# A change to a kernel

A Trainium2 kernel in Tile for eight cores. Each change is traced through the code before it is run; then its result is given, and at the end why.

## The inputs

From the reference program:

~~~python
D_MODEL = 1024
BATCH = 1
SEQ = 1024
DEPTH = 2
N_META = 16
D_CONV = 512
CONV_A_WIDTH = 3
DN_HEADS = 4
DN_HEAD_DIM = 128
DN_DIM = DN_HEADS * DN_HEAD_DIM
DN_CONV_WIDTH = 4
DN_CHUNK = 64
D_MIX = D_CONV + DN_DIM
IN_DIM = 3 * D_CONV + 4 * DN_DIM + 2 * DN_HEADS
SWA_HEADS = 16
SWA_KV_HEADS = 4
SWA_HEAD_DIM = 64
SWA_WINDOW = 128
SWA_BLOCK = 128
D_FF = 2816
FFN_CONV_WIDTH = 3
EPS = 1e-6
N_EVEN = (DEPTH + 1) // 2
N_ODD = DEPTH // 2
kernel_name = "hybrid_shortconv_gdn_swa_convffn_meta"
_drawn_inputs = setup_float32
def setup_float32(seed: int = 0) -> dict:
    key = jax.random.key(0)
    ks = jax.random.split(key, 24)
    nrm = lambda k, s, scale: jax.random.normal(k, s, jnp.float32) * scale
    gain = lambda k, s: 1.0 + 0.05 * jax.random.normal(k, s, jnp.float32)
    dt = jnp.exp(jax.random.uniform(ks[7], (N_EVEN, DN_HEADS), jnp.float32, np.log(1e-3), np.log(1e-1)))
    return {
        "x": nrm(ks[0], (BATCH, SEQ, D_MODEL), 1.0),
        "meta_tokens": nrm(ks[1], (N_META, D_MODEL), 1.0),
        "attn_norm_w": gain(ks[2], (DEPTH, D_MODEL)),
        "ffn_norm_w": gain(ks[3], (DEPTH, D_MODEL)),
        "mix_w_in": nrm(ks[4], (N_EVEN, D_MODEL, IN_DIM), D_MODEL ** -0.5),
        "conv_a_w": nrm(ks[5], (N_EVEN, CONV_A_WIDTH, D_CONV), CONV_A_WIDTH ** -0.5),
        "dn_conv_w": nrm(ks[6], (N_EVEN, DN_CONV_WIDTH, 3 * DN_DIM), DN_CONV_WIDTH ** -0.5),
        "dn_a_log": jnp.log(jax.random.uniform(ks[8], (N_EVEN, DN_HEADS), jnp.float32, 1.0, 16.0)),
        "dn_dt_bias": dt + jnp.log(-jnp.expm1(-dt)),
        "dn_norm_w": gain(ks[9], (N_EVEN, DN_HEAD_DIM)),
        "mix_w_out": nrm(ks[10], (N_EVEN, D_MIX, D_MODEL), D_MIX ** -0.5),
        "swa_wq": nrm(ks[11], (N_ODD, D_MODEL, SWA_HEADS * SWA_HEAD_DIM), D_MODEL ** -0.5),
        "swa_wk": nrm(ks[12], (N_ODD, D_MODEL, SWA_KV_HEADS * SWA_HEAD_DIM), D_MODEL ** -0.5),
        "swa_wv": nrm(ks[13], (N_ODD, D_MODEL, SWA_KV_HEADS * SWA_HEAD_DIM), D_MODEL ** -0.5),
        "swa_q_norm_w": gain(ks[14], (N_ODD, SWA_HEAD_DIM)),
        "swa_k_norm_w": gain(ks[15], (N_ODD, SWA_HEAD_DIM)),
        "swa_sinks": nrm(ks[16], (N_ODD, SWA_HEADS), 0.5),
        "swa_wo": nrm(ks[17], (N_ODD, SWA_HEADS * SWA_HEAD_DIM, D_MODEL), (SWA_HEADS * SWA_HEAD_DIM) ** -0.5),
        "ffn_w_up": nrm(ks[18], (DEPTH, D_MODEL, 2 * D_FF), D_MODEL ** -0.5),
        "ffn_conv_w": nrm(ks[19], (DEPTH, FFN_CONV_WIDTH, D_FF), FFN_CONV_WIDTH ** -0.5),
        "ffn_w_down": nrm(ks[20], (DEPTH, D_FF, D_MODEL), D_FF ** -0.5),
    }
def setup_float32(seed=0):
    import zlib
    import numpy as np
    out = dict(_drawn_inputs(seed))
    spreads = {}
    factors = {'swa_q_norm_w': 8.0, 'swa_k_norm_w': 8.0, 'swa_sinks': 8.0}
    for name, (base, spread) in spreads.items():
        noise = np.random.default_rng([zlib.crc32(name.encode()), seed]).standard_normal(out[name].shape)
        drawn = base * np.exp(spread * noise) if base else spread * noise
        out[name] = __import__('jax').numpy.asarray(drawn.astype(out[name].dtype))
    for name, factor in factors.items():
        out[name] = (out[name] * factor).astype(out[name].dtype)
    return out
def setup_inputs():
    return {k: jnp.asarray(v).astype(jnp.bfloat16) for k, v in setup_float32(0).items()}
~~~

## The kernel

This version passes the check below. Parts that the changes do not touch are left out, as marked.

~~~python
import numpy as np
import ml_dtypes
from concourse import mybir, bass
from concourse.libnrt import PhysicalAddress, get_dma_mask_from_physical, logical_to_physical_core_id
from concourse.kernels.custom_comms.operand import DstId, remote_transfer
BF = mybir.dt.bfloat16
F16 = mybir.dt.float16
F32 = mybir.dt.float32
AF = mybir.ActivationFunctionType
OP = mybir.AluOpType
GROUPS = [list(range(8))]
EPS = 1e-6
T = 520
C = 104
NCH = 5
HALO0 = 10
W0 = T + HALO0
HF = 8
EXT = 144
KW = 247
CAXES = ("core_b", "hbm")
NEG = -1e30
TW = (312, 208)
TO = (0, 312)
def input_shard_spec():
    return {
        "conv_a_w": (None, None, CAXES),
        "dn_a_log": (None, CAXES),
        "dn_dt_bias": (None, CAXES),
        "mix_w_out": (None, None, CAXES),
        "swa_wq": (None, None, CAXES),
        "swa_wk": (None, None, CAXES),
        "swa_wv": (None, None, CAXES),
        "swa_sinks": (None, CAXES),
        "swa_wo": (None, None, CAXES),
        "ffn_conv_w": (None, None, CAXES),
        "ffn_w_down": (None, CAXES, None),
    }
def _tables():
    bf = ml_dtypes.bfloat16
    ident = np.eye(128, dtype=bf)
    j = np.arange(C)[:, None]
    i = np.arange(C)[None, :]
    incl = (j <= i).astype(bf)
    strict = (j < i).astype(bf)
    lv = []
    for b in (1, 2, 4, 8, 16, 32, 64):
        lv.append(((i // (2 * b) == j // (2 * b)) & ((i // b) % 2 == 1) & ((j // b) % 2 == 0)).astype(bf))
    cm = np.zeros((128, 9, C), dtype=bf)
    for n, m in enumerate([incl, strict] + lv):
        cm[:C, n] = m
    triu = np.zeros((128, 2, C), dtype=np.float32)
    triu[:C, 0] = (j <= i)
    triu[:C, 1] = np.eye(C)
    blk = np.zeros((128, 128), dtype=bf)
    blk[:64, :64] = 1
    blk[64:, 64:] = 1
    consts = np.concatenate([ident, blk, np.ones((128, 128), bf), cm.reshape(128, -1)], axis=1)
    am = np.full((8, C, NCH, KW), NEG, dtype=np.float32)
    for r in range(8):
        s = r // 4
        for t in range(NCH):
            q = T * s + C * t + np.arange(C)[:, None]
            kk = T * s + C * t - 127 + np.arange(231)[None, :]
            ok = (kk >= 16) & (q - kk >= 0) & (q - kk < 128)
            am[r, :, t, :231][ok] = 0.0
            mk = np.arange(16)[None, :]
            okm = mk <= q
            am[r, :, t, 231:][okm] = 0.0
    am = am.astype(bf).reshape(8 * C, NCH * KW)
    sm = np.zeros((8, 128, 2), dtype=np.float32)
    sm[4:, :, 0] = 1.0
    sm[:4, :, 1] = 1.0
    sel = np.zeros((8, 8, 2, 128), dtype=np.float32)
    for r in range(8):
        for q in range(8):
            sel[r, q, int(q // 4 != r // 4)] = 1.0
    return consts, triu, am, sm.reshape(8 * 128, 2), sel.reshape(64, 256)
def _send(tc, cc, sem, plan):
    for arm in tc.SwitchCoreId([mybir.EngineType.Pool], n=512):
        base = arm.logical - arm.logical % 8
        me = arm.logical % 8
        taken = 0
        trs = []
        todo = plan(me)
        order = sorted(range(len(todo)), key=lambda q: (todo[q][0] // 4 == me // 4))
        for q in order:
            dr, ne, src, dst = todo[q]
            pd = logical_to_physical_core_id((base + dr) % 128, arm.node_id_4 & 1, trn_type="TRN2")
            free = get_dma_mask_from_physical(arm.pa.phys, pd) & ~taken
            es = [e for e in range(16) if free >> e & 1][:ne]
            assert len(es) == ne, (me, dr, hex(free))
            m = sum(1 << e for e in es)
            taken |= m
            pa = PhysicalAddress.from_phys(pd)
            trs.append(remote_transfer(dst_ids=[DstId(rid=pa.rid, pnc=pa.pnc)], dma_engine_mask=m,
                                       remote_sem=sem.sem, src=src, dst=dst))
        if trs:
            cc.remote_dma_fused(trs)
def kernel(tc, ins, outs):
    nc = tc.nc
    consts_np, triu_np, am_np, sm_np, sel_np = _tables()
    d_const = nc.inline_tensor(consts_np, name="k_const")
    d_triu = nc.inline_tensor(triu_np.reshape(128, -1), name="k_triu")
    d_am = nc.inline_tensor(am_np, name="k_am")
    d_sm = nc.inline_tensor(sm_np, name="k_sm")
    d_sel = nc.inline_tensor(sel_np, name="k_sel")
    pid = nc.sync.partition_id()
    cc_ = pid % 4
    ss_ = pid // 4
    with tc.sbuf_pool(name="sb", bufs=1) as sb, tc.psum_pool(name="pp", bufs=1) as pp:
        stack = [sb]
        opened = {}
        def push(name):
            cm_ = tc.sbuf_pool(name=name, bufs=1, reuse_waits="tile")
            opened[name] = cm_
            stack.append(cm_.__enter__())
        def pop(name):
            stack.pop()
            opened[name].__exit__(None, None, None)
        def st(name, shape, dt=F16, **kw):
            return stack[-1].tile(shape, dt, name=name, **kw)
        def P2(name="p2"):
            return pp.tile([128, 2, 512], F32, name=name, tag="p2", bufs=3)
        def P1(name="p1", dt=F32):
            return pp.tile([128, 512 if dt == F32 else 1024], dt, name=name, tag="p1", bufs=2)
        rS = st("rS", [128, 128])
        rBig = st("rBig", [128, 22 * T], BF)
        rYa = rBig[:, 0:4 * T].rearrange("p (c t) -> p c t", c=4)
        rYp = [rBig[:, 4 * T:4 * T + 4 * TW[0]].bitcast(F16).rearrange("p (c t) -> p c t", c=4),
               rBig[:, 4 * T + 4 * TW[0]:8 * T].bitcast(F16).rearrange("p (c t) -> p c t", c=4)]
        rR0 = rBig[:, 8 * T:14 * T].rearrange("p (j m t) -> p j m t", j=3, m=2)
        o1 = 14 * T + 8 * TW[0]
        rOp = [rBig[:, 14 * T:o1].bitcast(F16).rearrange("p (c i t) -> p c i t", c=4, i=2),
               rBig[:, o1:22 * T].bitcast(F16).rearrange("p (c i t) -> p c i t", c=4, i=2)]
        rF = rBig[0:C, 0:8 * NCH * 256].rearrange("p (r n f) -> p r n f", r=8, n=NCH)
        hx = [st(f"hx{n}", [128, 2, 4, T]) for n in range(2)]
        hx.append(hx[0])
        hq = [st(f"hq{n}", [8, T], F32) for n in range(3)]
        hext_n = [HF, EXT, HF]
        he = [st(f"he{n}", [128, 4, 2, hext_n[n]]) for n in range(3)]
        rR1 = st("rR1", [128, 3, 2, T], BF)
        rR = [rR0, rR1[:]]
        res = st("res", [128, 2, T], F32)
        id16 = st("id16", [128, 128])
        con = st("con", [128, 3 * 128 + 9 * C], BF)
        tri = st("tri", [128, 2, C], F32)
        sm = st("sm", [128, 2], F32)
        NR = 70
        pr = st("pr", [NR, 128], BF)
        pr2 = st("pr2", [NR, 128], BF)
        nc.gpsimd.memset(pr2[:], 0.0)
        prm = st("prm", [128, NR], F32)
        gsc = st("gsc", [C, 2], BF)
        snk = st("snk", [C, 4], BF)
        wout = st("wout", [128, 4, 2, 256], BF)
        wup = [st("wup0", [128, 8, 2, 704], BF), None]
        wdn = [st("wdn0", [128, 6, 4, 256], BF), None]
        sel = st("sel", [8, 2, 128], F32)
        mhalf = st("mhalf", [128, 1], F32)
        nc.gpsimd.memset(mhalf[:], -0.5)
        epc = st("epc", [128, 2], F32)
        nc.gpsimd.memset(epc[:, 0:1], EPS)
        nc.gpsimd.memset(epc[:, 1:2], 4 * EPS)
        push("pA0")
        hnT = st("hnT", [128, 8, W0])
        win = st("win", [128, 8, 7, 128], BF)
        wba = st("wba", [128, 8, 2], BF)
        dgc = st("dgc", [128, 15, 128], BF)
        xr = st("xr", [106, 5, 256], BF)
        fAr = st("fAr", [26, 256], BF)
        fBr = st("fBr", [26, 256], BF)
        nc.gpsimd.memset(fAr[:], 0.0)
        push("pA1")
        x = ins["x"][0]
        meta = ins["meta_tokens"]
        dma = nc.sync.dma_start
        xt = st("xt", [106, 5, 1024], BF)
        fA = st("fA", [26, 1024], BF)
        fB = st("fB", [26, 1024], BF)
        nc.vector.memset(fA[:], 0.0)
        xc = bass.ds(cc_ * 256, 256)
        dma(out=xt[:, 1, :], in_=x[bass.ds(ss_ * 520 + 80, 106), :])
        dma(out=xt[:, 2, :], in_=x[bass.ds(ss_ * 520 + 186, 106), :])
# ... lines 185 to 195 left out
        def load_win(g):
            dma(out=win[:, :, g, :], in_=wiv[:, :, g, bass.ds(cc_ * 128, 128)])
# ... lines 198 to 231 left out
        for l in range(2):
            for tp in range(3):
                r0 = 32 + 18 * l + 6 * tp
                sd(out=pr2[r0:r0 + 5, :], in_=ins["ffn_conv_w"][l, tp, 0:640].rearrange("(k p) -> k p", p=128))
                sd(out=pr2[r0 + 5:r0 + 6, 0:64], in_=ins["ffn_conv_w"][l, tp:tp + 1, 640:704])
        sd(out=snk[:], in_=ins["swa_sinks"][0:1, :].broadcast_to([C, 4]))
        def load_ffn(l):
            v = ins["ffn_w_up"][l].rearrange("(k p) (g f) -> p k g f", p=128, g=2)
            for k in range(8):
                dma(out=wup[l][:, k], in_=v[:, k, :, bass.ds(cc_ * 704, 704)])
            for q in range(4):
                col = ((pid + (1 + q)) % 4) * 256
                dma(out=wdn[l][:, 0:5, q, :],
                    in_=ins["ffn_w_down"][l, 0:640, bass.ds(col, 256)].rearrange("(k p) d -> p k d", p=128))
                dma(out=wdn[l][0:64, 5, q, :], in_=ins["ffn_w_down"][l, 640:704, bass.ds(col, 256)])
        load_ffn(0)
        with tc.collective(
            replica_groups=GROUPS,
            shared_outs=[rS[:], rBig[:], rR1[:]] + [t[:] for t in hx[:2] + hq + he],
            sems=24,
        ) as cc:
            sems = list(cc.sems)
            def ag(src, dst_of, n_eng=4):
                return lambda r: [(4 * (r // 4) + j, n_eng, src, dst_of(r % 4)) for j in range(4)]
            V, A, PE, G = nc.vector, nc.scalar, nc.tensor, nc.gpsimd
            def rsq(o, i, scale, eps):
                e = {EPS: 0, 4 * EPS: 1}[eps]
                A.activation(o, i, AF.Sqrt, scale=scale, bias=epc[0:o.shape[0], e:e + 1])
                V.reciprocal(o, o)
            V.tensor_scalar(out=fB[:], in0=fB[:], scalar1=sm[0:26, 0:1], scalar2=None, op0=OP.mult)
            V.scalar_tensor_tensor(out=xt[0:26, 0, :], in0=fA[:], scalar=sm[0:26, 1:2], in1=fB[:], op0=OP.mult, op1=OP.add)
            V.tensor_copy(id16[:], ident)
            ptp = P1("ptp", BF)
            PE.transpose(ptp[:, 0:8], pr[0:8, :], ident[0:8, 0:8])
            V.tensor_copy(prm[:, 0:8], ptp[:, 0:8])
            ssq0 = st("ssq0", [106, 5], F32)
            junk = st("junk", [128, 1024])
            rs0 = st("rs0", [106, 5], F32)
            xn = st("xn", [106, 5, 1024])
            for t in (1, 2, 3, 4, 0):
                A.activation(junk[0:106, :], xt[:, t, :], AF.Square, accum_out=ssq0[:, t:t + 1])
                V.tensor_scalar(out=rs0[:, t:t + 1], in0=ssq0[:, t:t + 1], scalar1=1.0 / 1024, scalar2=EPS, op0=OP.mult, op1=OP.add)
# ... lines 274 to 283 left out
            def proj(g):
                p = P2(f"pj{g}")
                for hf in range(2):
                    for k in range(8):
                        PE.matmul(p[:, hf, 0:265], lhsT=win[:, k, g, :], rhs=hnT[:, k, 265 * hf:265 * hf + 265],
                                  start=(k == 0), stop=(k == 7))
                return p
# ... lines 291 to 296 left out
            def conv(src, q0, taps):
                p = P2("pcv")
                for hf in range(2):
                    for tp in range(taps):
                        o = HALO0 - (taps - 1) + tp + 260 * hf
                        PE.matmul(p[:, hf, 0:260], lhsT=dgc[:, q0 + tp, :], rhs=src[:, o:o + 260],
                                  start=(tp == 0), stop=(tp == taps - 1))
                return p
            def v2(ap):
                return ap.rearrange("p (a b) -> p a b", a=2)
            def silu2(p, name, dt=F16):
                th = st(name + "_th", [128, T], F32, tag="th", bufs=2)
                A.activation(v2(th[:]), p[:, :, 0:260], AF.Tanh, scale=0.5)
                y = st(name, [128, T], dt)
                V.scalar_tensor_tensor(out=v2(y[:]), in0=v2(th[:]), scalar=1.0, in1=p[:, :, 0:260], op0=OP.add, op1=OP.mult)
                return y
# ... lines 313 to 339 left out
            SL = [(n // 3, n % 3) for n in range(NCH)]
            BK = [(0, 0, 3), (1, 3, 2)]
            def slot(p, n, w=C, rows=128):
                b, q = SL[n]
                return p[0:rows, b, w * q:w * q + w]
            def bank(p, b, cnt, w=C, rows=128):
                return p[0:rows, b, 0:w * cnt].rearrange("p (n c) -> p n c", n=cnt)
# ... lines 347 to 362 left out
            DT = st("DT", [C, NCH, C], F32)
# ... lines 364 to 394 left out
            AT = st("AT", [C, NCH, C])
# ... lines 396 to 402 left out
            Y = st("Y0", [C, NCH, C], tag="invY", bufs=2)
            V.tensor_tensor(out=Y[:], in0=idb.broadcast_to([C, NCH, C]), in1=ATm[:, 0], op=OP.subtract)
            X = st("X0", [C, NCH, C], tag="invX", bufs=2)
# ... lines 406 to 411 left out
            for q in range(1, 7):
                pP = P2("pP")
                R = st(f"R{q}", [C, NCH, C], tag="invR", bufs=2)
# ... lines 415 to 425 left out
                if q < 6:
# ... lines 427 to 432 left out
                    X = Xn
                Y = Yn
# ... lines 435 to 450 left out
            QK = st("QK", [C, NCH, C])
# ... lines 452 to 456 left out
            for pr_ in ((0, 1), (2, 3), (4,)):
                pu = P1("pu")
                for q, n in enumerate(pr_):
                    PE.matmul(pu[0:C, 256 * q:256 * q + 256], lhsT=Y[:, n, :], rhs=vk[:, n, :], start=True, stop=True)
                A.activation(uw[:, pr_[0]:pr_[-1] + 1, :].rearrange("p a b -> p (a b)"), pu[0:C, 0:256 * len(pr_)], AF.Copy)
            MT = st("MT", [128, NCH, 128])
            pm = P2("pm")
            for n in range(1, NCH):
                PE.matmul(slot(pm, n, w=128), lhsT=uw[:, n, 128:256], rhs=kd[:, n, :], start=True, stop=True)
            for n in range(1, NCH):
                V.scalar_tensor_tensor(out=MT[:, n, :], in0=ident, scalar=edr[:, n, C - 1:C], in1=slot(pm, n, w=128),
                                       op0=OP.mult, op1=OP.subtract)
            SP = st("SP", [128, NCH + 1, 256])
            V.tensor_copy(SP[:, 0, 128:256], ident)
            p0 = P1("ps0")
            PE.matmul(p0[:, 0:128], lhsT=kd[:, 0, :], rhs=uw[:, 0, 0:128], start=True, stop=True)
            PE.matmul(p0[:, 128:256], lhsT=kd[:, 0, :], rhs=uw[:, 0, 128:256], start=True, stop=True)
            A.activation(SP[:, 1, 0:128], p0[:, 0:128], AF.Copy)
            V.scalar_tensor_tensor(out=SP[:, 1, 128:256], in0=ident, scalar=edr[:, 0, C - 1:C], in1=p0[:, 128:256],
                                   op0=OP.mult, op1=OP.subtract)
            for n in range(1, NCH):
                pS = P1("pS")
                PE.matmul(pS[:, 0:128], lhsT=kd[:, n, :], rhs=uw[:, n, 0:128], start=True, stop=False)
                PE.matmul(pS[:, 0:128], lhsT=MT[:, n, :], rhs=SP[:, n, 0:128], start=False, stop=True)
                if n < NCH - 1:
                    PE.matmul(pS[:, 128:256], lhsT=MT[:, n, :], rhs=SP[:, n, 128:256], start=True, stop=True)
                    V.tensor_copy(SP[:, n + 1, :], pS[:, 0:256])
                else:
                    V.tensor_copy(SP[:, n + 1, 0:128], pS[:, 0:128])
            _send(tc, cc, sems[0], lambda r: [((r + 4) % 8, 8, SP[:, NCH, 0:128], rS[:])])
            cc.wait_inc(sems[0], 8, acquire=[rS[:]])
            gi = st("gi", [128, W0])
            pg = proj(0)
            A.activation(v2(gi[:]), pg[:, :, 0:265], AF.Copy)
            pg = proj(2)
            gh = st("gh", [128, W0])
            V.tensor_tensor(out=v2(gh[:]), in0=v2(gi[:]), in1=pg[:, :, 0:265], op=OP.mult)
            pca = conv(gh, 12, 3)
            ca = st("ca", [128, T])
            A.activation(v2(ca[:]), pca[:, :, 0:260], AF.Copy)
            def proj_main(g):
                p = P2(f"pj{g}")
                for hf in range(2):
                    for k in range(8):
                        PE.matmul(p[:, hf, 0:260], lhsT=win[:, k, g, :], rhs=hnT[:, k, HALO0 + 260 * hf:HALO0 + 260 * hf + 260],
                                  start=(k == 0), stop=(k == 7))
                return p
            pg = proj_main(1)
            ya = st("ya", [128, T], BF)
            V.tensor_tensor(out=v2(ya[:]), in0=v2(ca[:]), in1=pg[:, :, 0:260], op=OP.mult)
            _send(tc, cc, sems[1], ag(ya[:], lambda c: rYa[:, c]))
            cc.wait_inc(sems[1], 16, acquire=[rYa])
            pz = proj_main(6)
            z2 = silu2(pz, "z2")
            hw = st("hw", [128, 1], F32)
            V.tensor_scalar(out=hw[:], in0=prm[:, 29:30], scalar1=0.5, scalar2=None, op0=OP.mult)
            V.tensor_scalar(out=z2[:], in0=z2[:], scalar1=hw[:], scalar2=None, op0=OP.mult)
            ptp = P1("ptp2", BF)
            PE.transpose(ptp[:, 0:NR], pr2[:], ident[0:NR, 0:NR])
            V.tensor_copy(prm[:, 8:14], ptp[:, 8:14])
            V.tensor_copy(prm[:, 30:NR], ptp[:, 30:NR])
            V.tensor_scalar(out=prm[:, 30:31], in0=prm[:, 30:31], scalar1=0.125, scalar2=None, op0=OP.mult)
            V.tensor_scalar(out=fBr[:], in0=fBr[:], scalar1=sm[0:26, 0:1], scalar2=None, op0=OP.mult)
            V.scalar_tensor_tensor(out=xr[0:26, 0, :], in0=fAr[:], scalar=sm[0:26, 1:2], in1=fBr[:], op0=OP.mult, op1=OP.add)
            for i in range(2):
                p = P1("prs", BF)
                for t in range(5):
                    PE.transpose(p[:, 106 * t:106 * t + 106], xr[:, t, 128 * i:128 * i + 128], ident[0:106, 0:106])
                A.activation(res[:, i, :], p[:, HALO0:W0], AF.Copy)
            pG = P2("pG")
            for n in range(NCH):
                PE.matmul(slot(pG, n), lhsT=uw[:, n, 128:256], rhs=QK[:, n, :], start=True, stop=True)
            GT = st("GT", [128, NCH, C])
# ... lines 530 to 532 left out
            for n in range(NCH):
                PE.matmul(slot(pR, n), lhsT=SP[:, n, 128:256], rhs=GT[:, n, :], start=True, stop=True)
            RT = st("RT", [128, NCH, C])
            for b, f, cnt in BK:
                A.activation(RT[:, f:f + cnt], bank(pR, b, cnt), AF.Copy)
            sA = st("sA", [128, 128])
            V.tensor_scalar(out=sA[:], in0=rS[:], scalar1=sm[:, 0:1], scalar2=None, op0=OP.mult)
            pO = P2("pO")
            for n in range(NCH):
                PE.matmul(slot(pO, n), lhsT=uw[:, n, 0:128], rhs=QK[:, n, :], start=True, stop=False)
                if n > 0:
                    PE.matmul(slot(pO, n), lhsT=SP[:, n, 0:128], rhs=GT[:, n, :], start=False, stop=False)
                PE.matmul(slot(pO, n), lhsT=sA[:], rhs=RT[:, n, :], start=False, stop=True)
            z3 = z2[:].rearrange("p (n c) -> p n c", n=NCH)
            for b, f, cnt in BK:
                osq = st("osq", [128, 3, C], BF, tag="osq", bufs=2)
                A.activation(osq[:, 0:cnt], bank(pO, b, cnt), AF.Square)
                pn = P1("pno")
                PE.matmul(pn[:, 0:C * cnt], lhsT=ones, rhs=osq[:, 0:cnt].rearrange("p n c -> p (n c)"), start=True, stop=True)
                orn = st("orn", [128, 3, C], F32, tag="orn", bufs=2)
                yb = st(f"yb{b}", [128, cnt, C])
                rsq(orn[:, 0:cnt].rearrange("p n c -> p (n c)"), pn[:, 0:C * cnt], 1.0 / 128, EPS)
                V.tensor_tensor(out=orn[:, 0:cnt], in0=orn[:, 0:cnt], in1=z3[:, f:f + cnt], op=OP.mult)
                V.tensor_tensor(out=yb[:], in0=orn[:, 0:cnt], in1=bank(pO, b, cnt), op=OP.mult)
                _send(tc, cc, sems[2 + b], ag(yb[:].rearrange("p a b -> p (a b)"), lambda c, b=b: rYp[b][:, c]))
                cc.wait_inc(sems[2 + b], 16, acquire=[rYp[b]])
            pop("pA2")
            pop("pA0")
            push("pB")
            wq = st("wq", [128, 8, 256], BF)
            dma(out=wq[:], in_=ins["swa_wq"][0].rearrange("(k p) f -> p k f", p=128))
            wkk = st("wkk", [128, 8, 128], BF)
            dma(out=wkk[:, :, 0:64], in_=ins["swa_wk"][0].rearrange("(k p) f -> p k f", p=128))
            dma(out=wkk[:, :, 64:128], in_=ins["swa_wk"][0].rearrange("(k p) f -> p k f", p=128))
            wv = st("wv", [128, 8, 64], BF)
            dma(out=wv[:], in_=ins["swa_wv"][0].rearrange("(k p) f -> p k f", p=128))
            amt = st("amt", [C, NCH, KW], BF)
            dma(out=amt[:].rearrange("p a b -> p (a b)"), in_=d_am[bass.ds(pid * C, C), :])
            wo = st("wo", [128, 4, 2, 256], BF)
            dma(out=wo[:].rearrange("p c i d -> p (c i) d"), in_=ins["swa_wo"][0].rearrange("(k p) d -> p k d", p=128))
            wup[1] = st("wup1", [128, 8, 2, 704], BF)
            wdn[1] = st("wdn1", [128, 6, 4, 256], BF)
            load_ffn(1)
            def out_proj(wt, groups):
                ps = [P2(f"po{m}") for m in range(2)]
# ... lines 578 to 582 left out
                for g in groups:
                    for m in range(2):
                        for (b, c, i, ap) in g:
                            PE.matmul(ps[m][:, b, 0:TW[b]], lhsT=wt[:, c, i, 128 * m:128 * m + 128], rhs=ap,
                                      start=(cnt[m][b] == 0), stop=(cnt[m][b] == tot[b] - 1))
                            cnt[m][b] += 1
                return ps
            hq_tiles = {}
            def residual_and_gather(idx, ps, tw, wcol, sg):
                to = (0, tw[0])
                n = hext_n[idx]
                hs = st(f"hs{idx}", [128, 2, T], tag="hs", bufs=2)
                sq = st(f"hsq{idx}", [128, 2, T], BF, tag="hsq")
                ex_ = st(f"hse{idx}", [128, 2, n])
                for m in range(2):
                    for b in range(2):
                        sl = slice(to[b], to[b] + tw[b])
                        V.tensor_tensor(out=res[:, m, sl], in0=res[:, m, sl], in1=ps[m][:, b, 0:tw[b]], op=OP.add)
                    V.tensor_scalar(out=hs[:, m, :], in0=res[:, m, :], scalar1=prm[:, wcol + m:wcol + m + 1], scalar2=None, op0=OP.mult)
                    _send(tc, cc, sg[m], ag(hs[:, m, :], lambda c, m=m: hx[idx][:, m, c]))
                    cc.wait_inc(sg[m], 16, acquire=[hx[idx][:, m]])
                    A.activation(sq[:, m, :], res[:, m, :], AF.Square)
                if n == HF:
                    V.tensor_copy(ex_[:], hs[:, :, T - HF:T])
                else:
                    V.tensor_copy(ex_[:, :, 0:16], hs[:, :, 0:16])
                    V.tensor_copy(ex_[:, :, 16:n], hs[:, :, T - 128:T])
                row = st(f"row{idx}", [1, T], F32, tag="row")
                for hf in range(2):
                    pq = P1("pq")
                    for m in range(2):
                        PE.matmul(pq[0:1, 0:260], lhsT=ones[:, 0:1], rhs=sq[:, m, 260 * hf:260 * hf + 260],
                                  start=(m == 0), stop=(m == 1))
                    A.activation(row[:, 260 * hf:260 * hf + 260], pq[0:1, 0:260], AF.Copy)
                def plan(r):
                    return ([(j, 1, row[:], hq[idx][r:r + 1, :]) for j in range(8)]
                            + [(4 * (1 - r // 4) + j, 1, ex_[:], he[idx][:, r % 4]) for j in range(4)])
                _send(tc, cc, sg[2], plan)
                cc.wait_inc(sg[2], 12, acquire=[hq[idx][:], he[idx][:]])
                rbc = st(f"rbc{idx}", [128, n + T], F32, tag="rbc")
                def emit_rbc():
                    pb_ = [P1("pbc0"), P1("pbc1")]
                    for hf in range(2):
                        PE.matmul(pb_[hf][:, 0:260], lhsT=sel[:, 0, :], rhs=hq[idx][:, 260 * hf:260 * hf + 260], start=True, stop=True)
                    if n == HF:
                        PE.matmul(pb_[0][:, 260:260 + n], lhsT=sel[:, 1, :], rhs=hq[idx][:, T - n:T], start=True, stop=True)
                    else:
                        PE.matmul(pb_[0][:, 260:276], lhsT=sel[:, 1, :], rhs=hq[idx][:, 0:16], start=True, stop=True)
                        PE.matmul(pb_[0][:, 276:404], lhsT=sel[:, 1, :], rhs=hq[idx][:, T - 128:T], start=True, stop=True)
                    rsq(rbc[:, n:n + 260], pb_[0][:, 0:260], 1.0 / 1024, EPS)
                    rsq(rbc[:, 0:n], pb_[0][:, 260:260 + n], 1.0 / 1024, EPS)
                    rsq(rbc[:, n + 260:], pb_[1][:, 0:260], 1.0 / 1024, EPS)
                return rbc, emit_rbc
            def ffn(l, idx, rbc, emit_rbc, sr_):
                H, E = hx[idx], he[idx]
                wu, wd = wup[l], wdn[l]
                cw = 32 + 18 * l
                push(f"pF{l}")
                act = st(f"act{l}", [128, 6, T], tag="act")
                def mm(p, M, lhs_of, i):
                    for hf in range(2):
                        for c in range(4):
                            PE.matmul(p[0:M, hf, 0:260], lhsT=lhs_of(2 * c + i), rhs=H[:, i, c, 260 * hf:260 * hf + 260],
                                      start=(i == 0 and c == 0), stop=(i == 1 and c == 3))
                def mmh(p, M, lhs_of):
                    for c in range(4):
                        for i in range(2):
                            PE.matmul(p[0:M, 0, 260:260 + HF], lhsT=lhs_of(2 * c + i), rhs=E[:, c, i, :],
                                      start=(c == 0 and i == 0), stop=(c == 3 and i == 1))
                tiles = []
                for m in range(6):
                    M = 128 if m < 5 else 64
                    for g in range(2):
                        tiles.append((m, M, g, lambda q, m=m, M=M, g=g: wu[:, q, g, 128 * m:128 * m + M]))
                pss = {}
                for n in range(3):
# ... lines 659 to 664 left out
                for n in range(12):
# ... lines 666 to 671 left out
                    if g == 0:
# ... lines 673 to 680 left out
                        V.scalar_tensor_tensor(out=cv[0:M], in0=gs[0:M, HF - 2:HF - 2 + T], scalar=prm[0:M, cw + m:cw + m + 1], in1=cv[0:M],
                                               op0=OP.mult, op1=OP.add)
                        sg = st("sg", [128, T], tag="sg", bufs=2)
                        A.activation(sg[0:M], cv[0:M], AF.Silu)
                        sr = st("sr", [128, T], F32, tag="sr", bufs=2)
                        G.tensor_tensor(out=sr[0:M], in0=sg[0:M], in1=rbc[0:M, HF:], op=OP.mult)
                    else:
                        V.tensor_tensor(out=v2(act[0:M, m, :]), in0=v2(sr[0:M]), in1=p[0:M, :, 0:260], op=OP.mult)
                pt = st(f"pt{l}", [128, 3, 2, T], BF, tag="pt")
                own = []
                for j in range(4):
                    for m in range(2):
                        p = P2("pdn")
                        for hf in range(2):
                            for k in range(6):
                                K = 128 if k < 5 else 64
                                PE.matmul(p[:, hf, 0:260], lhsT=wd[0:K, k, j, 128 * m:128 * m + 128],
                                          rhs=act[0:K, k, 260 * hf:260 * hf + 260], start=(k == 0),
                                          stop=(k == 5 and j < 3))
                        if j < 3:
                            if m:
                                V.tensor_copy(v2(pt[:, j, m, :]), p[:, :, 0:260])
                            else:
                                A.activation(v2(pt[:, j, m, :]), p[:, :, 0:260], AF.Copy)
                        else:
                            own.append(p)
                    if j < 3:
                        def planj(r, j=j):
                            return [(4 * (r // 4) + (r % 4 + 1 + j) % 4, 16, pt[:, j], rR[l][:, j])]
                        _send(tc, cc, sr_[j], planj)
                        cc.wait_inc(sr_[j], 16, acquire=[rR[l][:, j]])
                for j in range(3):
                    for m in range(2):
                        for hf in range(2):
                            PE.matmul(own[m][:, hf, 0:260], lhsT=ident, rhs=rR[l][:, j, m, 260 * hf:260 * hf + 260],
                                      start=False, stop=(j == 2))
                pop(f"pF{l}")
                return own
            ms = tc.manual_schedule(engines={mybir.EngineType.PE})
            ms.__enter__()
            ps = out_proj(wout, [[(b, c, 0, rYa[:, c, TO[b]:TO[b] + TW[b]]) for b in range(2) for c in range(4)]]
                          + [[(b, c, 1, rYp[b][:, c]) for c in range(4)] for b in range(2)])
            rbc, emit = residual_and_gather(0, ps, TW, 8, sems[4:7])
            ps = ffn(0, 0, rbc, emit, sems[7:10])
            rbc, emit = residual_and_gather(1, ps, (260, 260), 10, sems[10:13])
            H, E = hx[1], he[1]
            push("pAt")
            def qkv(p, lhs_of, M, i):
                for hf in range(2):
                    for c in range(4):
                        PE.matmul(p[0:M, hf, 0:260], lhsT=lhs_of(2 * c + i), rhs=H[:, i, c, 260 * hf:260 * hf + 260],
                                  start=(i == 0 and c == 0), stop=(i == 1 and c == 3))
            def qkve(p, lhs_of, M):
                for q in range(8):
                    c, i = q // 2, q % 2
                    PE.matmul(p[0:M, 0, 260:260 + EXT], lhsT=lhs_of(q), rhs=E[:, c, i, :], start=(q == 0), stop=(q == 7))
            def norm_sq(src, n, name):
                sq = st(name + "sq", [128, n], BF)
                V.tensor_tensor(out=sq[:], in0=src, in1=src, op=OP.mult)
                return sq
            def norm_mm(sq, n):
                p = P2("phn")
                half = n // 2
                for hf in range(2):
                    PE.matmul(p[:, hf, 0:half], lhsT=blk, rhs=sq[:, half * hf:half * hf + half], start=True, stop=True)
                return p
            def norm_fin(src, p, n, wcol, name):
                half = n // 2
                rn = st(name + "rn", [128, n], F32)
                rsq(v2(rn[:]), p[:, :, 0:half], 1.0 / 64, EPS)
                o = st(name, [128, n])
                V.scalar_tensor_tensor(out=o[:], in0=src, scalar=prm[:, wcol:wcol + 1], in1=rn[:], op0=OP.mult, op1=OP.mult)
                return o
            kl = lambda q: wkk[:, q, :]
            ql = [lambda q, m=m: wq[:, q, 128 * m:128 * m + 128] for m in range(2)]
            vl = lambda q: wv[:, q, :]
            pq_ = [P2("pq0"), P2("pq1")]
            pk = P2("pk")
# ... lines 759 to 768 left out
            for m in range(2):
                q1.append(st(f"q1{m}", [128, T]))
                V.tensor_tensor(out=v2(q1[m][:]), in0=pq_[m][:, :, 0:260], in1=v2(rbc[:, EXT:]), op=OP.mult)
                qsq.append(norm_sq(q1[m][:], T, f"qn{m}"))
            k1 = st("k1", [128, EXT + T])
            V.tensor_tensor(out=k1[:, 0:EXT], in0=pk[:, 0, 260:260 + EXT], in1=rbc[:, 0:EXT], op=OP.mult)
# ... lines 775 to 783 left out
            kn = norm_fin(k1[:], phk, EXT + T, 31, "kn")
            phq.append(norm_mm(qsq[1], T))
            qn.append(norm_fin(q1[1][:], phq[1], T, 30, "qn1"))
            v1 = st("v1", [64, EXT + T])
            V.tensor_tensor(out=v1[:, 0:EXT], in0=pv_[0:64, 0, 260:260 + EXT], in1=rbc[0:64, 0:EXT], op=OP.mult)
            V.tensor_tensor(out=v2(v1[:, EXT:]), in0=pv_[0:64, :, 0:260], in1=v2(rbc[0:64, EXT:]), op=OP.mult)
            mkv = []
            for src, P_, nm in ((kn, 128, "mk"), (v1, 64, "mv")):
                o = st(nm, [P_, 2, 16])
                V.tensor_scalar(out=o[:, 0], in0=src[0:P_, 0:16], scalar1=sm[0:P_, 0:1], scalar2=None, op0=OP.mult)
                V.scalar_tensor_tensor(out=o[:, 1], in0=src[0:P_, EXT:EXT + 16], scalar=sm[0:P_, 1:2], in1=o[:, 0], op0=OP.mult, op1=OP.add)
                mkv.append(o)
            kw = st("kw", [128, NCH, KW])
            vw = st("vw", [64, NCH, KW])
# ... lines 798 to 805 left out
            V.tensor_copy(snf[:].rearrange("p (e m) -> p e m", e=2), snk[:].rearrange("p (m e) -> p e m", m=2))
            oTp = [st(f"oT{b}", [128, 2, TW[b]]) for b in range(2)]
            def scores(t):
                psc = P2("psc")
                for m in range(2):
                    for e in range(2):
                        PE.matmul(psc[0:C, e, KW * m:KW * m + KW], lhsT=ident[0:C, 0:C], rhs=amt[:, t, :], start=True, stop=False)
                    for e in range(2):
                        PE.matmul(psc[0:C, e, KW * m:KW * m + KW], lhsT=qn[m][64 * e:64 * e + 64, C * t:C * t + C],
                                  rhs=kw[64 * e:64 * e + 64, t, :], start=False, stop=True)
                return psc
            def vtr(t):
                p = P1("pvt", F16)
                PE.transpose(p[:, 0:64], vw[:, t, 0:128], id16[0:64, 0:64])
                PE.transpose(p[0:119, 64:128], vw[:, t, 128:KW], id16[0:64, 0:64])
                V.tensor_copy(vt[:, t, 0, :], p[:, 0:64])
                V.tensor_copy(vt[0:119, t, 1, :], p[0:119, 64:128])
            def softmax(t, psc):
                sc4 = psc[0:C, :, 0:2 * KW].rearrange("p m (e k) -> p m e k", e=2)
                mx = st("mx", [C, 5, 4], F32, tag="mx", bufs=2)
                V.tensor_reduce(out=mx[:, 0].rearrange("p (m e) -> p m e", m=2), in_=sc4, axis=mybir.AxisListType.X, op=OP.max)
                V.tensor_tensor(out=mx[:, 0], in0=mx[:, 0], in1=snf[:], op=OP.max)
                V.tensor_scalar(out=mx[:, 1], in0=mx[:, 0], scalar1=-1.0, scalar2=None, op0=OP.mult)
# ... lines 829 to 838 left out
            def pv(t, Pm, dg):
                ppt = P2("ppt")
                for h in range(4):
                    PE.matmul(ppt[:, 0, C * h:C * h + C], lhsT=Pm[:, h, 0:128], rhs=dg[:, h, :], start=True, stop=True)
                    PE.matmul(ppt[0:119, 1, C * h:C * h + C], lhsT=Pm[:, h, 128:KW], rhs=dg[:, h, :], start=True, stop=True)
                pT = st("pT", [128, 2, 4 * C], tag="pT", bufs=2)
                A.activation(pT[:, 0, :], ppt[:, 0, 0:4 * C], AF.Copy)
                V.tensor_copy(pT[0:119, 1, :], ppt[0:119, 1, 0:4 * C])
                return pT
            def av(t, pT):
                po = P1("po")
                for h in range(4):
                    e, m = h // 2, h % 2
                    o = po[64 * e:64 * e + 64, C * m:C * m + C]
                    PE.matmul(o, lhsT=vt[:, t, 0, :], rhs=pT[:, 0, C * h:C * h + C], start=True, stop=False)
                    PE.matmul(o, lhsT=vt[0:119, t, 1, :], rhs=pT[0:119, 1, C * h:C * h + C], start=False, stop=True)
                b, q = t // 3, t % 3
                V.tensor_copy(oTp[b][:, :, C * q:C * q + C], po[:, 0:2 * C].rearrange("p (m c) -> p m c", m=2))
                if t in (2, 4):
                    _send(tc, cc, sems[13 + b], ag(oTp[b][:], lambda c: rOp[b][:, c]))
                    cc.wait_inc(sems[13 + b], 16, acquire=[rOp[b]])
            sc_ = {0: scores(0)}
            vtr(0)
            vtr(1)
            sm_ = {0: softmax(0, sc_[0])}
            sc_[1] = scores(1)
            for t in range(2, NCH):
                vtr(t)
            prev = None
            for t in range(NCH):
                if t + 1 < NCH:
                    sm_[t + 1] = softmax(t + 1, sc_[t + 1])
                pT = pv(t, *sm_[t])
                if t + 2 < NCH:
                    sc_[t + 2] = scores(t + 2)
                av(t, pT)
            ps = out_proj(wo, [[(b, c, i, rOp[b][:, c, i]) for c in range(4) for i in range(2)] for b in range(2)])
            pop("pAt")
            rbc, emit = residual_and_gather(2, ps, TW, 12, sems[15:18])
            ps = ffn(1, 2, rbc, emit, sems[18:21])
            hf_ = st("hfin", [128, 2, T])
            for m in range(2):
                V.tensor_tensor(out=v2(hf_[:, m, :]), in0=v2(res[:, m, :]), in1=ps[m][:, :, 0:260], op=OP.add)
            ob = st("ob", [C, NCH, 256], BF)
            for t in range(NCH):
                p = P1("pob", F16)
                for m in range(2):
                    PE.transpose(p[0:C, 128 * m:128 * m + 128], hf_[:, m, C * t:C * t + C], id16[:])
                if t % 2:
                    V.tensor_copy(ob[:, t, :], p[0:C, 0:256])
                else:
                    A.activation(ob[:, t, :], p[0:C, 0:256], AF.Copy)
            _send(tc, cc, sems[21], lambda r: [(0, 8, ob[:], rF[:, r])])
            for arm in tc.SwitchCoreId([mybir.EngineType.Pool], n=512):
                if arm.logical % 8 == 0:
                    cc.wait_inc(sems[21], 64, acquire=[rF])
            out = outs[0][0]
            for s in range(2):
                for t in range(NCH):
                    lo = 16 if (s == 0 and t == 0) else 0
                    r0 = T * s + C * t - 16
                    eng = nc.sync if t % 2 else nc.scalar
                    eng.dma_start(out=out[r0 + lo:r0 + C, :].rearrange("p (c f) -> p c f", c=4),
                                  in_=rF[lo:C, 4 * s:4 * s + 4, t, :])
            ms.__exit__(None, None, None)
            pop("pB")
~~~

## The check

Each version is built for the chip and then run in the instruction-level simulator with its race detector on. The run must end, and the outputs must be finite and agree with the reference within bounds. A version can fail by a data race, a semaphore race, a deadlock, NaN or inf, wrong values, a read of memory that it has not written, or a refusal by the build. The simulator fills memory that was never written with NaN and refuses most reads of bytes that still belong to an earlier tile. Tile gives a tile its slot at its first write; tiles of one tag take their slots in the order in which the code first writes them, while other ready work may be reordered; a deadlock over slots is found when the kernel is built.

## Change 1, to the kernel above

~~~diff
--- before.py
+++ after.py
@@ -20,6 +20,7 @@
 KW = 247
 CAXES = ("core_b", "hbm")
 NEG = -1e30
+NSEM = 22
 TW = (312, 208)
 TO = (0, 312)
 def input_shard_spec():
@@ -76,8 +77,9 @@
         for q in range(8):
             sel[r, q, int(q // 4 != r // 4)] = 1.0
     return consts, triu, am, sm.reshape(8 * 128, 2), sel.reshape(64, 256)
-def _send(tc, cc, sem, plan):
-    for arm in tc.SwitchCoreId([mybir.EngineType.Pool], n=512):
+def _send(tc, cc, sem, plan, locals_):
+    lsem = cc.sems[NSEM + len(locals_)]
+    for arm in tc.SwitchCoreId([mybir.EngineType.Pool], n=256):
         base = arm.logical - arm.logical % 8
         me = arm.logical % 8
         taken = 0
@@ -96,7 +98,9 @@
             trs.append(remote_transfer(dst_ids=[DstId(rid=pa.rid, pnc=pa.pnc)], dma_engine_mask=m,
                                        remote_sem=sem.sem, src=src, dst=dst))
         if trs:
-            cc.remote_dma_fused(trs)
+            cc.remote_dma_fused(trs, local_sem=lsem)
+            count = bin(taken).count("1")
+    locals_.append((lsem, count))
 def kernel(tc, ins, outs):
     nc = tc.nc
     consts_np, triu_np, am_np, sm_np, sel_np = _tables()
@@ -248,9 +252,10 @@
         with tc.collective(
             replica_groups=GROUPS,
             shared_outs=[rS[:], rBig[:], rR1[:]] + [t[:] for t in hx[:2] + hq + he],
-            sems=24,
+            sems=2 * NSEM,
         ) as cc:
             sems = list(cc.sems)
+            lsems = []
             def ag(src, dst_of, n_eng=4):
                 return lambda r: [(4 * (r // 4) + j, n_eng, src, dst_of(r % 4)) for j in range(4)]
             V, A, PE, G = nc.vector, nc.scalar, nc.tensor, nc.gpsimd
@@ -483,8 +488,8 @@
                     V.tensor_copy(SP[:, n + 1, :], pS[:, 0:256])
                 else:
                     V.tensor_copy(SP[:, n + 1, 0:128], pS[:, 0:128])
-            _send(tc, cc, sems[0], lambda r: [((r + 4) % 8, 8, SP[:, NCH, 0:128], rS[:])])
-            cc.wait_inc(sems[0], 8, acquire=[rS[:]])
+            _send(tc, cc, sems[0], lambda r: [((r + 4) % 8, 8, SP[:, NCH, 0:128], rS[:])], lsems)
+            cc.wait_inc(sems[0], 8, expected_ns=4500, acquire=[rS[:]])
             gi = st("gi", [128, W0])
             pg = proj(0)
             A.activation(v2(gi[:]), pg[:, :, 0:265], AF.Copy)
@@ -504,8 +509,8 @@
             pg = proj_main(1)
             ya = st("ya", [128, T], BF)
             V.tensor_tensor(out=v2(ya[:]), in0=v2(ca[:]), in1=pg[:, :, 0:260], op=OP.mult)
-            _send(tc, cc, sems[1], ag(ya[:], lambda c: rYa[:, c]))
-            cc.wait_inc(sems[1], 16, acquire=[rYa])
+            _send(tc, cc, sems[1], ag(ya[:], lambda c: rYa[:, c]), lsems)
+            cc.wait_inc(sems[1], 16, expected_ns=4500, acquire=[rYa])
             pz = proj_main(6)
             z2 = silu2(pz, "z2")
             hw = st("hw", [128, 1], F32)
@@ -554,8 +559,8 @@
                 rsq(orn[:, 0:cnt].rearrange("p n c -> p (n c)"), pn[:, 0:C * cnt], 1.0 / 128, EPS)
                 V.tensor_tensor(out=orn[:, 0:cnt], in0=orn[:, 0:cnt], in1=z3[:, f:f + cnt], op=OP.mult)
                 V.tensor_tensor(out=yb[:], in0=orn[:, 0:cnt], in1=bank(pO, b, cnt), op=OP.mult)
-                _send(tc, cc, sems[2 + b], ag(yb[:].rearrange("p a b -> p (a b)"), lambda c, b=b: rYp[b][:, c]))
-                cc.wait_inc(sems[2 + b], 16, acquire=[rYp[b]])
+                _send(tc, cc, sems[2 + b], ag(yb[:].rearrange("p a b -> p (a b)"), lambda c, b=b: rYp[b][:, c]), lsems)
+                cc.wait_inc(sems[2 + b], 16, expected_ns=4500, acquire=[rYp[b]])
             pop("pA2")
             pop("pA0")
             push("pB")
@@ -599,8 +604,8 @@
                         sl = slice(to[b], to[b] + tw[b])
                         V.tensor_tensor(out=res[:, m, sl], in0=res[:, m, sl], in1=ps[m][:, b, 0:tw[b]], op=OP.add)
                     V.tensor_scalar(out=hs[:, m, :], in0=res[:, m, :], scalar1=prm[:, wcol + m:wcol + m + 1], scalar2=None, op0=OP.mult)
-                    _send(tc, cc, sg[m], ag(hs[:, m, :], lambda c, m=m: hx[idx][:, m, c]))
-                    cc.wait_inc(sg[m], 16, acquire=[hx[idx][:, m]])
+                    _send(tc, cc, sg[m], ag(hs[:, m, :], lambda c, m=m: hx[idx][:, m, c]), lsems)
+                    cc.wait_inc(sg[m], 16, expected_ns=4500, acquire=[hx[idx][:, m]])
                     A.activation(sq[:, m, :], res[:, m, :], AF.Square)
                 if n == HF:
                     V.tensor_copy(ex_[:], hs[:, :, T - HF:T])
@@ -617,8 +622,8 @@
                 def plan(r):
                     return ([(j, 1, row[:], hq[idx][r:r + 1, :]) for j in range(8)]
                             + [(4 * (1 - r // 4) + j, 1, ex_[:], he[idx][:, r % 4]) for j in range(4)])
-                _send(tc, cc, sg[2], plan)
-                cc.wait_inc(sg[2], 12, acquire=[hq[idx][:], he[idx][:]])
+                _send(tc, cc, sg[2], plan, lsems)
+                cc.wait_inc(sg[2], 12, expected_ns=4500, acquire=[hq[idx][:], he[idx][:]])
                 rbc = st(f"rbc{idx}", [128, n + T], F32, tag="rbc")
                 def emit_rbc():
                     pb_ = [P1("pbc0"), P1("pbc1")]
@@ -707,8 +712,8 @@
                     if j < 3:
                         def planj(r, j=j):
                             return [(4 * (r // 4) + (r % 4 + 1 + j) % 4, 16, pt[:, j], rR[l][:, j])]
-                        _send(tc, cc, sr_[j], planj)
-                        cc.wait_inc(sr_[j], 16, acquire=[rR[l][:, j]])
+                        _send(tc, cc, sr_[j], planj, lsems)
+                        cc.wait_inc(sr_[j], 16, expected_ns=4500, acquire=[rR[l][:, j]])
                 for j in range(3):
                     for m in range(2):
                         for hf in range(2):
@@ -855,8 +860,8 @@
                 b, q = t // 3, t % 3
                 V.tensor_copy(oTp[b][:, :, C * q:C * q + C], po[:, 0:2 * C].rearrange("p (m c) -> p m c", m=2))
                 if t in (2, 4):
-                    _send(tc, cc, sems[13 + b], ag(oTp[b][:], lambda c: rOp[b][:, c]))
-                    cc.wait_inc(sems[13 + b], 16, acquire=[rOp[b]])
+                    _send(tc, cc, sems[13 + b], ag(oTp[b][:], lambda c: rOp[b][:, c]), lsems)
+                    cc.wait_inc(sems[13 + b], 16, expected_ns=4500, acquire=[rOp[b]])
             sc_ = {0: scores(0)}
             vtr(0)
             vtr(1)
@@ -888,10 +893,12 @@
                     V.tensor_copy(ob[:, t, :], p[0:C, 0:256])
                 else:
                     A.activation(ob[:, t, :], p[0:C, 0:256], AF.Copy)
-            _send(tc, cc, sems[21], lambda r: [(0, 8, ob[:], rF[:, r])])
-            for arm in tc.SwitchCoreId([mybir.EngineType.Pool], n=512):
+            _send(tc, cc, sems[21], lambda r: [(0, 8, ob[:], rF[:, r])], lsems)
+            for arm in tc.SwitchCoreId([mybir.EngineType.Pool], n=256):
                 if arm.logical % 8 == 0:
-                    cc.wait_inc(sems[21], 64, acquire=[rF])
+                    cc.wait_inc(sems[21], 64, expected_ns=4500, acquire=[rF])
+            for ls, cnt in lsems:
+                cc.wait_inc(ls, cnt, block_collective=True)
             out = outs[0][0]
             for s in range(2):
                 for t in range(NCH):
~~~

### Trace

1. The hunks in order.
   - Constants: `NSEM = 22` is new.
   - `_send`: gains `locals_`, takes `lsem = cc.sems[NSEM + len(locals_)]`, and switches on 256 arms instead of 512. The fused call gains `local_sem=lsem`, `count` is the number of bits in `taken`, and one `(lsem, count)` is appended per call.
   - Collective: `sems=24` becomes `sems=2 * NSEM`, which is 44; `lsems = []` is new.
   - Each send site passes `lsems`: the state exchange (0), ya (1), yb (2, 3), residual gathers (4-6, 10-12, 15-17), ffn partials (7-9, 18-20), attention output (13, 14) and ob (21).
   - Each receive wait gains `expected_ns=4500`, with counts and `acquire` lists as before.
   - End: the final switch uses 256 arms, and a loop waits on every local semaphore with `block_collective=True`.
   - No tile, tag, shape, PSUM bank or compute operand changes.

2. Semaphore indices. Does any send index past the list, or share a local semaphore with another? The calls in trace order: state 1, ya 1, yb 2 (`b` = 0, 1), first residual 3, first ffn 3, second residual 3, attention 2 (`t in (2, 4)`, giving b = 0 and 1), third residual 3, second ffn 3, ob 1. That is 22 in all. The first takes `cc.sems[22]`, the twelfth `cc.sems[33]`, the last `cc.sems[43]`. The list holds 0 to 43. Remote semaphores use 0 to 21. The sets are disjoint and each local semaphore serves one send.

3. Total semaphores. The Trainium skill gives 256 hardware semaphores on the core, of which some are reserved. Twenty more are requested here. 44 and Tile's 27 logical processors make 71, so the printed numbers leave room.

4. Append position. Is `locals_.append` inside the arm loop, which would move `len(locals_)` from arm to arm? It is indented at the level of `for arm`, so it runs once after the loop. `lsem` is taken once before it. All arms of one send name the same semaphore.

5. The value of `count`. It is assigned per arm, and the last arm's value is kept. Does it hold for every core?
   - State: `ne` = 8, one destination, 8 engines for every `me`.
   - ag: four destinations of 4 engines, 16 for every core.
   - Row plan: eight entries of 1 and four of 1, 12.
   - planj: one entry of 16, 16.
   - ob: one entry of 8, 8.
   
   `taken` excludes used engines through `& ~taken`, and `assert len(es) == ne` forces the exact number. The popcount is therefore the sum of `ne`, the same on all arms. No plan is empty, so `count` is always bound.

6. The unit of one increment. Does a local completion count one per engine? The printed remote waits fix the remote unit: state 8 = 1 sender × 8 engines; ag 16 = 4 × 4; rows 12 = 8 × 1 + 4 × 1; ob 64 = 8 × 8. Each engine thus posts one remotely. The Trainium skill describes a DMA's completion as each participating engine's own +1, with the full count alone proving all data landed. A local count of one per engine matches the popcount. The builder's definition of `local_sem` is not printed, so a residual doubt stays here.

7. Final waits by value. First `(sems[22], 8)`, next `(sems[23], 16)`; a middle one, the row send of the first residual, `(sems[28], 12)`; last `(sems[43], 8)`. Could a different increment satisfy one? Each semaphore receives increments from one fused send on its own core, by step 2, and nothing in the code clears it. No wait is met by a foreign increment.

8. Could the loop hang? The 22 sends precede the loop in trace order and every core makes all of them, core 0 included for ob (`dr` = 0, with itself as destination). Completion of a remote write needs no action by the receiver: receivers wait on remote semaphores but hand out no credits. Core 0 waits for 64 on `sems[21]` first; the other seven cores issue their ob sends before their local waits, so core 0 depends on nothing that waits for core 0's loop. No cycle appears.

9. Fewer arms. Does 256 leave a core without an arm? `me` is `arm.logical % 8` and the destination is `(base + dr) % 128`, with `arm.node_id_4 & 1`. Logical ids 0 to 255 cover two nodes of 128 cores by that modulus. Both kinds of switch changed together, so send and final wait see one set of cores. An eight-core run sits within the range unless it is placed above id 255, which nothing shows.

10. Reuse of send sources. Local waits come only at the end, so can a source be overwritten while still being read? `row` has one slot, used by row0, row1, row2; `hs` has two, so hs2 takes hs0's slot; `pt` lives in a pool that is popped. The old call also had no explicit local wait before reuse. The new waits come too late to protect row1's write over row0.

11. That needs following. The source stays an operand of the traced send: `src=src` is unchanged, so Tile still has the read to order against. For row0, members of the same group return partials only after their row wait; for the other group there is no such reply before row1's write, so remote traffic alone does not order that pair. Safety there rests on how the fused call releases its source. If an explicit `local_sem` replaced an internal completion, a race would be possible. If the release were instead tied to the late wait, row1 would wait on a later instruction and the build would find a cycle. The printed code shows neither: the new wait names no tile, and its flag speaks of the collective. The doubt is real but has no line behind it.

12. Receive waits. `expected_ns` adds no buffer and changes no threshold; 8, 16, 12 and 64 stay, with `acquire` lists equal to before. A timing figure can move ready work in the schedule, but readers of rS, rYa, rYp, hx, hq, he, rR and rOp still depend on acquired tiles. PE order after `ms.__enter__()` is manual and unaltered. PSUM traffic is unchanged.

13. Output. The copies read `rF` after core 0's acquire of 64. The added loop sits between them and writes no bytes. No removed wait accompanies it, since every old wait remains.

14. Left-out lines contain parts of `ffn`, `out_proj`, the qk path and softmax; the send sites counted in step 2 are all printed, and no change is shown there.

15. Weighing. Indices, counts and progress all agree. The riskiest access is the write of row1 over row0's slot while a remote read may be pending. What closes it is the unchanged `src` operand in the traced `remote_transfer`; the builder's handling of `local_sem` stays unproven. No certain fault emerges, and the forecast is a pass, with a source-reuse race the main alternative.

Verdict before the run: it passes the check (chance of passing: 64 in 100).

### Result

The version failed with a data race.

~~~text
concourse.bass_interp.WorkerRaceCondition: Worker process crashed during simulation: 1 (exit code 1), 2 (exit code 1), 3 (exit code 1), 4 (exit code 1), 5 (exit code 1), 6 (exit code 1), 7 (exit code 1), 8 (exit code 1)
Worker 1 raised bass_rust.RaceCondition: Single-core race (core 0)
WRITE(snf_5057) without proper synchronization with prior op READ(pt0_3194) that updates collective_31_88 to 16, but this WRITE only waited on collective_31_88 >= 0. The prior op reads the source of core 0's remote-DMA group 10: 0 of 1 directions arrived. The prior op is SDMA packets on hostgen queue block 1 (after this core's REBASE #1) engines 0,1,2,3,4,5,6,7,8,9,10,11,12,13,14,15 (#9 on engine 0).
Prior Instruction I-3800 :  PL RemoteDMAHostgenTriggerAnt wait:S[monotonic_255]>=R[Pool_monotonic_255_cnt] out=[dt.bfloat16@rBig_103_set+6240:[[11440, 128], [1, 1040]]] in=[dt.bfloat16@pt0_3194_set+2080:[[3120, 128], [1, 1040]]] local_sem_update=SyncUpdate(sync_type='semaphore', id=132, ant_name='collective_31_88', update_mode='sem-add-imm', update_value=16, update_reg=None) dma_engine_masks=[65535] alu_ops=[0] n_srcs=[1] n_dsts=[1] dst_core_ids=[7] dst_routing_ids=[0] dst_write_sems=[110] dst_write_sem_names=['collective_9_88'] src_core_ids=[256] src_read_sems=[256] src_read_sem_names=['']  l [cut]
Current Instruction I-5058 : DVE TensorCopy wait:S[Activation_88]>=62 out=[dt.float32@snf_5057_set:[[4, 104], [1, 4]]] in=[dt.bfloat16@snk_123_set:[[4, 104], [1, 2], [2, 2]]]  layer=timed_kernel
Prior Instruction Traceback:
File "kernel.py", line 729, in kernel
ps = ffn(0, 0, rbc, emit, sems[7:10])
File "kernel.py", line 715, in ffn
_send(tc, cc, sr_[j], planj, lsems)
File "kernel.py", line 101, in _send
cc.remote_dma_fused(trs, local_sem=lsem)
~~~

## Trying a fix

The message says that core 0's DVE write of `snf` waited for `collective_31_88 >= 0`, while the send from `pt0` reads its source until that semaphore is 16. The offset +2080 is `j=2`, the tenth send, so its local semaphore is 22 + 9 = 31. `local_sem=lsem` set this off: completion of the source read is now the caller's to announce. The loop that announces it stands at the end, names no buffer, and comes after `pop("pF0")` and the writes of `pAt`, whose `snf` likely took those bytes. Steps 10 and 11 raised this doubt and dismissed it. Every send has the slip. The repair tried here announces each count behind its own send with the sources in `acquire_for_writing`; `_send` covers all sites. The late loop must go, since it would announce each count twice. The line that carries the instruction is cut.

~~~diff
--- before.py
+++ after.py
@@ -101,4 +101,9 @@
             cc.remote_dma_fused(trs, local_sem=lsem)
             count = bin(taken).count("1")
+    srcs = []
+    for _, _, src, _ in todo:
+        if all(src is not s for s in srcs):
+            srcs.append(src)
+    cc.wait_inc(lsem, count, acquire_for_writing=srcs)
     locals_.append((lsem, count))
 def kernel(tc, ins, outs):
@@ -620,7 +625,8 @@
                                   start=(m == 0), stop=(m == 1))
                     A.activation(row[:, 260 * hf:260 * hf + 260], pq[0:1, 0:260], AF.Copy)
+                row_src, ex_src = row[:], ex_[:]
                 def plan(r):
-                    return ([(j, 1, row[:], hq[idx][r:r + 1, :]) for j in range(8)]
-                            + [(4 * (1 - r // 4) + j, 1, ex_[:], he[idx][:, r % 4]) for j in range(4)])
+                    return ([(j, 1, row_src, hq[idx][r:r + 1, :]) for j in range(8)]
+                            + [(4 * (1 - r // 4) + j, 1, ex_src, he[idx][:, r % 4]) for j in range(4)])
                 _send(tc, cc, sg[2], plan, lsems)
                 cc.wait_inc(sg[2], 12, expected_ns=4500, acquire=[hq[idx][:], he[idx][:]])
@@ -898,6 +904,4 @@
                 if arm.logical % 8 == 0:
                     cc.wait_inc(sems[21], 64, expected_ns=4500, acquire=[rF])
-            for ls, cnt in lsems:
-                cc.wait_inc(ls, cnt, block_collective=True)
             out = outs[0][0]
             for s in range(2):
~~~

Each source's bytes now carry a pending count, so a later writer such as `snf` or `row1` waits for the local semaphore, and the kernel's end waits for all 22 counts. The declaration executes nothing, so it holds no engine itself. The main risk is the unit: the message proves 16 only for the full mask, and sends of 8 or 12 engines rest on one increment per engine. A smaller risk is the form of the source list. Chance of passing: 77 in 100.

The patched version passed the check.

The run confirms that a count announced behind each send, naming its sources, lets the check pass; it was not run on a chip. The patch cures the fault. It gives up the closing `block_collective=True` Pool waits, and the kernel's end waits for the 22 counts instead. The lines that allocate `snf` are left out, but the report sets its write against the read of `pt0`, so the two share bytes. The shared `row_src` and `ex_src` were not tested alone.

## Why change 1 failed

Settled rule from the tools' source: later writes of a buffer wait for a count if the buffer is in `acquire=` or `acquire_for_writing=` of its `wait_inc`; the late loop's calls name none. Before change 1 the call had no `local_sem`, and its default likely protected the sources.

On a chip the harm is possible: the Trainium skill says only the full completion count is a DMA's ordering, so an unfinished read could send `snf` bytes as partial sums. Not run.

The trace in hindsight. Steps 10 and 11 were at the fault and let it go. Step 11 says "`src=src` is unchanged, so Tile still has the read to order against", which step 15 repeats as what closes the risk; step 11 then calls the doubt real "but has no line behind it". The lines were there: `local_sem=lsem`, and a `wait_inc` on it that names no tile, while every receive wait does carry `acquire=`.

Step 10 also watched `row0` against `row1`; the source of the reported pair lay in the popped pool, which that step mentions only in passing.

Step 8 reads the loop as real Pool waits, which is right with `block_collective=True`. Its talk of receivers waiting on remote semaphores is loose: those calls by default only declare. For the same reason its sentence that core 0 waits for 64 on `sems[21]` first is false: that call, inside a switch arm and without `block_collective`, holds no engine, and later accesses of `rF` wait for the count. The counts in steps 2, 5 and 7 recount correctly, and the patched version passed with the same local counts, one per engine, as step 6 read them.

To carry over. When a send is given its own local completion semaphore, find for each source what orders the rewrite of its slot or popped pool after the read: a `wait_inc` on that semaphore that names the source and stands before the rewrite, or another chain of waits that implies it. One wait at the end without buffers protects no write that comes before it.
